# A change to a kernel

A Trainium2 kernel in raw Bass. Each change is traced through the code before it is run; then its result is given, and at the end why.

## The inputs

From the reference program:

~~~python
D_MODEL = 1024
BATCH = 1
SEQ = 256
DEPTH = 2
CHUNK = 64
N_EVEN = (DEPTH + 1) // 2
N_ODD = DEPTH // 2
EPS = 1e-6
NEG_INF = -1e30
HEAD_DIM = 64
A_HEADS = 8
A_KV_HEADS = 2
A_GROUP = A_HEADS // A_KV_HEADS
A_WINDOW = 128
A_WIN_CHUNKS = A_WINDOW // CHUNK
B_HEADS = 8
B_LEFT_CHUNKS = 8
B_MAX_REL = 256
A_Q_W = A_HEADS * HEAD_DIM
A_KV_W = A_KV_HEADS * HEAD_DIM
B_W = B_HEADS * HEAD_DIM
IN_W = A_Q_W + 2 * A_KV_W + 3 * B_W
IN_SPLITS = [A_Q_W, A_Q_W + A_KV_W, A_Q_W + 2 * A_KV_W, A_Q_W + 2 * A_KV_W + B_W, A_Q_W + 2 * A_KV_W + 2 * B_W]
MIX_W = A_Q_W + B_W
C_HEADS = 16
C_Q_LORA = 384
C_KV_LORA = 256
C_NOPE = 64
C_ROPE = 32
C_QK = C_NOPE + C_ROPE
C_V = 64
ROPE_THETA = 10000.0
Q_BLOCK = 128
D_FF = 2816
N_EXPERTS = 8
TOP_K = 2
EXPERT_FF = 3584
kernel_name = "hybrid_chunk_causal_swa_u2_mla_moe"
~~~

The reference program's inputs, by name, type and shape:

~~~text
x: float32 [1, 256, 1024]
ev_attn_norm: float32 [1, 1024]
ev_w_in: float32 [1, 1024, 2304]
ev_a_q_norm: float32 [1, 64]
ev_a_k_norm: float32 [1, 64]
ev_a_sinks: float32 [1, 8]
ev_b_q_norm: float32 [1, 64]
ev_b_k_norm: float32 [1, 64]
ev_b_rel_bias: float32 [1, 8, 513]
ev_w_out: float32 [1, 1024, 1024]
ev_ffn_norm: float32 [1, 1024]
ev_w_gate: float32 [1, 1024, 2816]
ev_w_up: float32 [1, 1024, 2816]
ev_w_down: float32 [1, 2816, 1024]
od_attn_norm: float32 [1, 1024]
od_w_dq: float32 [1, 1024, 384]
od_q_a_norm: float32 [1, 384]
od_w_uq: float32 [1, 384, 1536]
od_w_dkv: float32 [1, 1024, 288]
od_kv_a_norm: float32 [1, 256]
od_w_ukv: float32 [1, 256, 2048]
od_q_norm: float32 [1, 96]
od_k_norm: float32 [1, 96]
od_w_o: float32 [1, 1024, 1024]
od_ffn_norm: float32 [1, 1024]
od_router: float32 [1, 1024, 8]
od_e_gate: float32 [1, 8, 1024, 3584]
od_e_up: float32 [1, 8, 1024, 3584]
od_e_down: float32 [1, 8, 3584, 1024]
~~~

## The kernel

This version passes the check below. Parts that the changes do not touch are left out, as marked.

~~~python
from contextlib import ExitStack
import numpy as np
import concourse.bass as bass
from concourse import mybir
ALU = mybir.AluOpType
ACT = mybir.ActivationFunctionType
AX = mybir.AxisListType
F32 = mybir.dt.float32
F32R = mybir.dt.float32r
I32 = mybir.dt.int32
U32 = mybir.dt.uint32
P = 128
D = 1024
KD = D // P
SEQ = 256
TB = SEQ // P
CHUNK = 64
# ... lines 18 to 22 left out
MAX_REL = 256
C_HEADS, C_NOPE, C_ROPE, C_V = 16, 64, 32, 64
C_QK = C_NOPE + C_ROPE
Q_LORA, KV_LORA = 384, 256
# ... lines 27 to 32 left out
NW = 512
RING = 7
# ... lines 35 to 44 left out
CHUNKS = (2, 2, 2, 1)
A_Q, A_K, A_V, B_Q, B_K, B_V = 0, 512, 640, 768, 1280, 1792
C_ID, C_TRI, C_IOTA, C_DIST, C_MASK, C_ROT = 0, 128, 256, 384, 768, 1152
C_TOK = C_ROT + TB * 2 * C_ROPE
C_ALL = C_TOK + TB
G_FWD = {0: 0, 1: KD, 2: 2 * KD, 3: 3 * KD}
G_QA = 4 * KD
# ... lines 52 to 66 left out
def constants():
# ... lines 68 to 71 left out
    for b, at, keys in ((0, 0, P), (1, P, 2 * P)):
        q = (b * P + np.arange(P))[:, None]
        k = np.arange(keys)[None, :]
        qc, kc = q // CHUNK, k // CHUNK
# ... lines 76 to 86 left out
def plan(w):
    pieces, quarters = [], []
    def add(stage, src, nk, n, place, kind="", c=0):
# ... lines 90 to 93 left out
        pieces.append(dict(stage=stage, src=src, nk=nk, n=n, place=place, kind=kind, c=c, per=per,
                           q0=first, q1=len(quarters)))
# ... lines 96 to 115 left out
    for j, (stage, src, nk, n) in enumerate(small):
# ... lines 117 to 132 left out
def trunk(nc, a, out):
# ... lines 134 to 137 left out
    pieces, quarters = plan(weights)
# ... lines 139 to 147 left out
    stage_pieces = lambda s: [n for n, p in enumerate(pieces) if p["stage"] == s]
    with ExitStack() as ctx:
        def sb(name, shape, dt=F32):
            return ctx.enter_context(nc.sbuf_tensor(name, shape, dt))
        def sem(name):
            return ctx.enter_context(nc.semaphore(name))
# ... lines 154 to 165 left out
        cst = sb("cst", [P, C_ALL])
# ... lines 167 to 169 left out
        gq = sb("gq", [P, C_QK])
        gk = sb("gk", [P, C_QK])
        sinks = sb("sinks", [P, A_HEADS])
        eps = sb("eps", [P, 1])
        ss = sb("ss", [P, 68])
        rt = sb("rt", [P, 68])
        rinv = sb("rinv", [P, 68])
# ... lines 177 to 180 left out
        kr = sb("kr", [P, TB, C_ROPE])
        ident = cst[:, C_ID:C_ID + P]
        NORM = 66
        scratch = ring[:, 5:7, :].rearrange("p a b -> p (a b)")
        proj = scratch[:, 0:TB * IN_W].rearrange("p (t n) -> p t n", t=TB)
        kv = scratch[:, 0:4096].rearrange("p (t n) -> p t n", t=TB)
        qc = scratch[:, 4096:7168].rearrange("p (t n) -> p t n", t=TB)
        kbuf = scratch[:, 7168:7168 + KBUFS * TB * C_QK].rearrange("p (b t n) -> p b t n", b=KBUFS, t=TB)
        hf = h[:, :, :].rearrange("p t n -> p (t n)")
        gsf = gs[:, :, :].rearrange("p t n -> p (t n)")
        acf = act_t[:, :, :].rearrange("p t n -> p (t n)")
        qkT = hf[:, 0:1024].rearrange("p (b n) -> p b n", b=2)
# ... lines 193 to 199 stand in the diff
        lkv = gsf[:, 0:TB * (KV_LORA + C_ROPE)].rearrange("p (t n) -> p t n", t=TB)
        bank = [ctx.enter_context(nc.psum_tensor(f"bank{i}", [P, NW], F32)) for i in range(8)]
        arrived = [sem(f"arrived{i}") for i in range(RING)]
        first_arrived = [sem(f"first_arrived{j}") for j in range(4)]
        hi_ready = sem("hi_ready")
        lo_ready = sem("lo_ready")
        quarter_used = sem("quarter_used")
        x_loaded = [sem("x_loaded_0"), sem("x_loaded_1")]
        consts_loaded = sem("consts_loaded")
        tables_loaded = sem("tables_loaded")
        rows_loaded = sem("rows_loaded")
        gains_loaded = sem("gains_loaded")
# ... lines 212 to 221 left out
        hT_hi_ready = sem("hT_hi_ready")
        hT_lo_ready = sem("hT_lo_ready")
        copied_act = sem("copied_act")
        copied_dve = sem("copied_dve")
        x_added = sem("x_added")
        squared = sem("squared")
        head_ss = sem("head_ss")
# ... lines 229 to 235 stand in the diff
        braw_loaded = sem("braw_loaded")
        bias_ready = sem("bias_ready")
        k_ready = sem("k_ready")
        qk_turned = sem("qk_turned")
        qkT_ready = sem("qkT_ready")
        scored = sem("scored")
        max_ready = sem("max_ready")
# ... lines 243 to 255 left out
        lat_rinv = sem("lat_rinv")
# ... lines 257 to 259 left out
        lin = []
        na = nd = 0
        for s in ("in", "out", "dq", "dkv", "uq", "ukv", "o"):
            for j, n in enumerate(stage_pieces(s)):
                add = s in ("out", "o")
                na, nd = na + (not add), nd + (not add)
# ... lines 266 to 269 left out
        stage_lin = lambda s: [(i, c) for i, c in enumerate(lin) if c["stage"] == s]
# ... lines 271 to 337 left out
        placed = sem("placed")
        idx_ready = sem("idx_ready")
        idx_taken = sem("idx_taken")
        gate_taken = sem("gate_taken")
        gathered = sem("gathered")
        rows_turned = sem("rows_turned")
# ... lines 344 to 350 stand in the diff
        def _(sp):
            sp.dma_start(cst[:, 0:C_DIST], const[:, 0:C_DIST]).then_inc(consts_loaded, 16)
            for half in range(2):
                cols = slice(half * NW, (half + 1) * NW)
                sp.dma_start(xres[:, :, cols], x_in[0].rearrange("(t p) d -> p t d", p=P)[:, :, cols])\
                  .then_inc(x_loaded[half], 16)
                for j in (2 * half, 2 * half + 1):
                    sp.dma_start(ring[:, 0, j * QUARTER:(j + 1) * QUARTER].rearrange("p (k n) -> p k n", k=2),
                                 pieces[0]["src"][:, 2 * j:2 * j + 2, :]).then_inc(first_arrived[j], 16)
            for n, p in enumerate(pieces):
                if n == 0:
                    sp.dma_start(cst[:, C_DIST:], const[:, C_DIST:]).then_inc(tables_loaded, 16)
                    continue
                before = [m for m in range(n) if pieces[m]["place"] == p["place"]]
                if before:
                    sp.wait_ge(lo_ready, pieces[before[-1]]["q1"])
                if p["stage"] == "ffn" and p["place"] >= 5 and all(pieces[m]["stage"] != "ffn" for m in before):
                    sp.wait_ge(pv_done, HEADS0)
                dst = ring[:, p["place"], 0:p["nk"] * p["n"]].rearrange("p (k n) -> p k n", k=p["nk"])
                sp.dma_start(dst, p["src"]).then_inc(arrived[p["place"]], 16)
            def load(e, i, kind, c, part):
                at = sum(CHUNKS[:c]) * NW
                rows = D // CHUNKS[c]
                if kind == "down":
                    src = a["od_e_down"][0, bass.ds(e, 1), at + part * NW:at + (part + 1) * NW, :].rearrange(
                        "o (k p) n -> p (o k) n", p=P)
                else:
                    src = a["od_e_" + kind][0, bass.ds(e, 1), part * rows:(part + 1) * rows,
                                            at:at + CHUNKS[c] * NW].rearrange("o (k p) n -> p (o k) n", p=P)
                dst = ring[:, i % RING, :].rearrange("p (k n) -> p k n", k=src.shape[1])
                sp.dma_start(dst, src).then_inc(arrived[i % RING], 16)
            for i, (kind, c, part) in enumerate(order):
                if i < RING:
                    before = [m for m in range(len(pieces)) if pieces[m]["place"] == i]
                    sp.wait_ge(lo_ready, pieces[before[-1]]["q1"])
# ... lines 386 to 411 left out
        def experts_pe(pe, three, turn_norm):
# ... lines 413 to 447 left out
            def quarter(s, q):
# ... lines 449 to 451 left out
                for m in range(2):
                    wh, wl = (at[place_of(q)][:, 4 * m:4 * m + 4, :] for at in (e_hi_at, e_lo_at))
                    if kind == "down":
                        half = slice((4 * part + j) * P, (4 * part + j + 1) * P)
# ... lines 456 to 501 left out
        def _(pe):
# ... lines 503 to 507 left out
            def product(q, dst, s_hi, s_lo):
# ... lines 509 to 513 left out
                for k in range(k0, k0 + kn):
                    for t in range(TB):
                        for o in range(0, p["n"], NW):
                            m = min(NW, p["n"] - o)
                            at = (k - k0) * p["n"] + o
# ... lines 519 to 530 left out
            def turn_norm(n):
                for b in range(4):
# ... lines 533 to 536 left out
                    for kk in range(2):
                        for t in range(TB):
                            k = 2 * b + kk
                            at = kk * SEQ + t * P
                            mm = pe.transpose(bank[b][:, at:at + P], xres[:, t, k * P:(k + 1) * P], ident)
                    mm.then_inc(hT_turned, 1)
            def projection(stage, s_hi, s_lo):
                for i, c in stage_lin(stage):
                    if i >= 2:
                        prev = lin[i - 2]
                        pe.wait_ge(copied_act, prev["na"])
                        pe.wait_ge(copied_dve, prev["nd"])
                    p = pieces[c["piece"]]
                    for q in range(p["q0"], p["q1"]):
                        product(q, lambda t, half: bank[4 + 2 * (i % 2) + t], s_hi, s_lo)
            def attention(g0, g1):
                for i in range(g0, g1 + 5):
# ... lines 554 to 563 left out
                    if g0 <= j < g1:
# ... lines 565 to 569 left out
                        buf = qkT[0:w, j % 2, :]
# ... lines 571 to 590 left out
            def ffn():
                chunks = max(pieces[n]["c"] for n in stage_pieces("ffn")) + 1
                width = [min(NW, D_FF - c * NW) for c in range(chunks)]
                def turn(c):
                    pe.wait_ge(hidden_ready, c + 1)
                    for b in range(width[c] // P):
                        for t in range(TB):
                            at = (b % 2) * SEQ + t * P
# ... lines 599 to 620 left out
            pe.wait_ge(consts_loaded, 16)
            pe.wait_ge(gains_loaded, 16)
# ... lines 623 to 625 left out
            pe.wait_ge(queries_ready, 1)
# ... lines 627 to 632 left out
            projection("dq", sT(hT_hi), sT(hT_lo))
            projection("dkv", sT(hT_hi), sT(hT_lo))
            pe.wait_ge(copied_act, lin[stage_lin("dkv")[-1][0]]["na"])
            pe.wait_ge(copied_dve, lin[stage_lin("dkv")[-1][0]]["nd"])
            for k in range(5):
                for t in range(TB):
                    src = lat[:, t, k * P:(k + 1) * P] if k < 3 else lkv[:, t, (k - 3) * P:(k - 2) * P]
                    mm = pe.transpose(bank[k // 2][:, (k % 2) * SEQ + t * P:(k % 2) * SEQ + (t + 1) * P],
                                      src, ident)
            mm.then_inc(lat_turned, 1)
            pe.wait_ge(lat_lo, 5)
            projection("uq", sT(aT_hi), sT(aT_lo))
# ... lines 645 to 651 stand in the diff
            experts_pe(pe, three, turn_norm)
        def eights(ap):
            return ap.rearrange("p (a n) -> p a n", a=8)
        def experts_act(act, norm):
            act.wait_ge(gain_row_loaded, 32)
            act.activation(aT_hi[:, 0, 0:KD * N_EXP], router, ACT.Copy)\
               .then_inc(e_once, 1)
            norm(3)
            act.activation(rt[:, 0:1], eps[:, 0:1], ACT.Exp)
# ... lines 661 to 668 left out
            act.activation(gate_cur, gate_next, ACT.Copy).then_inc(gate_taken, 1)
# ... lines 670 to 677 left out
            act.wait_ge(quarter_used, NQ)
# ... lines 679 to 684 left out
            with act.Fori(0, slots) as s:
                def split(q):
# ... lines 687 to 690 left out
                    act.wait_ge(quarter_used, s * EQ + (NQ + same_place_before(q) + 1))
                    act.activation(e_hi_at[place_of(q)], eights(ring[:, i % RING, j * QUARTER:(j + 1) * QUARTER]),
                                   ACT.Copy).then_inc(hi_ready, 1)
                def turned(c):
# ... lines 695 to 698 left out
                for i, (kind, c, part) in enumerate(order):
# ... lines 700 to 704 left out
                    if kind == "gate" and whole:
                        act.wait_ge(quarter_used, s * EQ + (NQ + 4 * (i + 1)))
# ... lines 707 to 715 left out
                act.wait_ge(quarter_used, s * EQ + (NQ + EQ))
                act.wait_ge(gate_taken, s + 1)
                act.wait_ge(idx_taken, s + 1)
                for half in range(2):
                    o = act.activation(ye[:, half * NW:(half + 1) * NW], bank[4 + half][:, :], ACT.Copy,
                                       scale=gate_cur)
# ... lines 722 to 724 left out
                act.activation(gate_cur, gate_next, ACT.Copy).then_inc(gate_taken, 1)
        @block.scalar
        def _(act):
            step = [0]
            def link(ins):
                step[0] += 1
                ins.then_inc(act_step, 1)
                act.wait_ge(act_step, step[0])
            split = [0]
            def split_to(q1):
                while split[0] < min(q1, NQ):
                    q = split[0]
                    n, k0, kn = quarters[q]
                    p = pieces[n]
                    if n == 0:
                        act.wait_ge(first_arrived[q], 16)
                    elif k0 == 0:
                        act.wait_ge(arrived[p["place"]], 16 * (p["turn"] + 1))
                    if q >= SPLITS:
                        act.wait_ge(quarter_used, q - SPLITS + 1)
                    m = kn * p["n"]
                    at = k0 * p["n"]
                    act.activation(w_hi[:, q % SPLITS, 0:m], ring[:, p["place"], at:at + m], ACT.Copy)\
                       .then_inc(hi_ready, 1)
                    split[0] += 1
            def load_rows():
                for dst, keys in ((bias0, P), (bias1, 2 * P)):
                    src = bass.AP(a["ev_b_rel_bias"].tensor, MAX_REL + 1 - P,
                                  [[1, P], [2 * MAX_REL + 1, B_HEADS], [1, keys]])
                    act.dma_start(dst, src).then_inc(braw_loaded, 16)
                act.dma_start(sinks[:, :], a["ev_a_sinks"].to_broadcast([P, A_HEADS])).then_inc(rows_loaded, 16)
                act.dma_start(gq[:, :], a["od_q_norm"].to_broadcast([P, C_QK])).then_inc(rows_loaded, 16)
                act.dma_start(gk[:, :], a["od_k_norm"].to_broadcast([P, C_QK])).then_inc(rows_loaded, 16)
            def norm(n):
                if n == 0:
                    act.dma_start(g_rows[:, :], a["gains"]).then_inc(gains_loaded, 16)
# ... lines 761 to 764 left out
                for k in range(KD):
# ... lines 766 to 769 left out
                    act.activation(hT_hi[:, k, :], bank[k // 2][:, (k % 2) * SEQ:(k % 2 + 1) * SEQ], ACT.Copy,
                                   scale=g_cols[:, G_FWD[n] + k:G_FWD[n] + k + 1]).then_inc(hT_hi_ready, 1)
# ... lines 772 to 781 left out
                act.activation(rt[:, NORM:NORM + TB], ss[:, NORM:NORM + TB], ACT.Sqrt, bias=eps[:, 0:1],
                               scale=1.0 / D).then_inc(norm_sqrt, 1)
            def projection(stage, then=None):
                for i, c in stage_lin(stage):
                    p = pieces[c["piece"]]
                    for q in range(p["q0"], p["q1"]):
                        split_to(q + LEAD)
                    if not c["add"]:
                        act.wait_ge(quarter_used, p["q1"])
                        scale = 1.0
                        if stage in FACTOR:
                            col, ready, n = FACTOR[stage]
                            act.wait_ge(ready, n)
                            scale = rinv[:, col:col + 1]
                        act.activation(dest[stage](0, c["j"], c["n"]), bank[4 + 2 * (i % 2)][:, 0:c["n"]],
                                       ACT.Copy, scale=scale).then_inc(copied_act, 1)
                    if then is not None:
                        then(c["j"], lin[i])
            def attention(g0, g1):
                act.wait_ge(rows_loaded, 48)
                for i in range(g0, g1 + 5):
                    if i < g1:
                        w = sources(i)[3]
                        q_col, k_col = ((G_AQ, G_AK) if i < A_HEADS else (G_BQ, G_BK) if i < HEADS0
                                        else (G_CQ, G_CK))
                        act.wait_ge(qk_turned, i + 1)
                        for at, col in ((0, q_col), (SEQ, k_col)):
# ... lines 809 to 814 stand in the diff
                        b = j % 2
                        act.activation(sc[j % 3][:, 0:P], sc[j % 3][:, 0:P], ACT.Exp, bias=nmax[:, b, 0:1],
                                       accum_out=esum[:, b, 0:1])
                        e = act.activation(sc[j % 3][:, P:LANES], sc[j % 3][:, P:LANES], ACT.Exp, bias=nmax[:, b, 1:2],
                                           accum_out=esum[:, b, 1:2])
                        if j < A_HEADS:
                            e = act.activation(esum[:, b, 2:4], nmax[:, b, 0:2], ACT.Exp,
                                               bias=sinks[:, j:j + 1])
                        e.then_inc(exp_ready, 1)
                    j = i - 4
                    if g0 <= j < g1:
                        act.wait_ge(p_turned, j + 1)
                        act.activation(pT[:, j % 2, :], bank[4 + j % 2][:, 0:LANES], ACT.Copy)\
                           .then_inc(pT_ready, 1)
                    j = i - 5
# ... lines 830 to 835 stand in the diff
                    c = p["c"]
                    if p["kind"] == "down" and p["q1"] == pieces[stage_pieces("ffn")[-1]]["q1"]:
                        turned(c)
                    for q in range(p["q0"], p["q1"]):
                        split_to(q + LEAD)
                    if p["kind"] == "gate":
                        act.wait_ge(quarter_used, p["q1"])
                        act.wait_ge(rinv_ready, 2)
                        for t in range(TB):
                            s = act.activation(gs[:, t, 0:p["n"]], bank[gate_bank(c) + t][:, 0:p["n"]], ACT.Silu,
                                               scale=rinv[:, NORM + t:NORM + t + 1])
                        s.then_inc(silu_ready, 1)
                    if p["kind"] == "up" and c == 0 or p["kind"] == "down" and c < ffn_chunks - 2:
                        turned(c if p["kind"] == "up" else c + 1)
            ffn_chunks = (D_FF + NW - 1) // NW
            def turned(c):
# ... lines 852 to 857 left out
            def in_squares(j, chunk):
                if j in (1, 3):
                    act.wait_ge(copied_act, chunk["na"])
                    act.wait_ge(copied_dve, chunk["nd"])
                if j == 1:
                    for t in range(TB):
                        act.activation(hf[:, 640 * t:640 * t + 640], proj[:, t, 0:A_V], ACT.Square)\
                           .then_inc(squared, 1)
                if j == 2:
                    act.wait_ge(head_ss, 1)
                    act.activation(rt[:, 0:20], ss[:, 0:20], ACT.Sqrt, bias=eps[:, 0:1], scale=1.0 / HD)\
                       .then_inc(head_sqrt, 1)
                if j == 3:
                    for t in range(TB):
                        act.activation(hf[:, 1024 * t:1024 * t + 1024], proj[:, t, B_Q:B_V], ACT.Square)\
                           .then_inc(squared, 1)
                if j == 4:
                    act.wait_ge(head_ss, 2)
                    act.activation(rt[:, 20:52], ss[:, 20:52], ACT.Sqrt, bias=eps[:, 0:1], scale=1.0 / HD)\
                       .then_inc(head_sqrt, 1)
# ... lines 878 to 886 left out
            for k in range(5):
                col = G_QA + k
                act.activation(aT_hi[:, k, :], bank[k // 2][:, (k % 2) * SEQ:(k % 2 + 1) * SEQ], ACT.Copy,
                               scale=g_cols[:, col:col + 1]).then_inc(lat_hi, 1)
            act.wait_ge(copied_dve, lin[stage_lin("dkv")[-1][0]]["nd"])
            act.wait_ge(copied_act, lin[stage_lin("dkv")[-1][0]]["na"])
            for t in range(TB):
                act.activation(hf[:, 0:Q_LORA], lat[:, t, :], ACT.Square, accum_out=ss[:, 2 + t:3 + t])
                link(act.activation(hf[:, 384:384 + KV_LORA], lkv[:, t, 0:KV_LORA], ACT.Square,
                                    accum_out=ss[:, 4 + t:5 + t]))
                link(act.activation(hf[:, 0:C_ROPE], lkv[:, t, KV_LORA:], ACT.Square,
                                    accum_out=ss[:, 64 + t:65 + t]))
            act.activation(rt[:, 2:4], ss[:, 2:4], ACT.Sqrt, bias=eps[:, 0:1], scale=1.0 / Q_LORA)
# ... lines 900 to 942 stand in the diff
            dve.wait_ge(e_once, 1)
            dve.tensor_tensor(aT_lo[:, 0, 0:KD * N_EXP], router, aT_hi[:, 0, 0:KD * N_EXP].bitcast(F32), ALU.subtract)
            norm(3)
            for t in range(TB):
                o = dve.scalar_tensor_tensor(h[:, t, :], xres[:, t, :], rinv[:, NORM + t:NORM + t + 1], acf[:, 0:D],
                                             ALU.mult, ALU.mult)
# ... lines 949 to 1012 left out
            def take_gathered(first):
                for m in range(2):
                    dve.wait_ge(e_hi, first + m)
                    dve.tensor_tensor(hT_lo[:, 4 * m:4 * m + 4, 0:CAP],
                                      bank[1 + 2 * m][:, :].rearrange("p (a n) -> p a n", a=4),
                                      hT_hi[:, 4 * m:4 * m + 4, 0:CAP].bitcast(F32), ALU.subtract).then_inc(e_lo, 1)
            take_gathered(1)
            for q in range(AHEAD):
                i, j = q // 4, q % 4
                dve.wait_ge(hi_ready, NQ + q + 1)
                dve.tensor_tensor(e_lo_at[q], eights(ring[:, i, j * QUARTER:(j + 1) * QUARTER]),
                                  e_hi_at[q].bitcast(F32), ALU.subtract).then_inc(lo_ready, 1)
            with dve.Fori(0, slots) as s:
                def split(q):
                    i, j = q // 4, q % 4
                    dve.wait_ge(hi_ready, s * EQ + (NQ + q + 1))
                    dve.tensor_tensor(e_lo_at[place_of(q)], eights(ring[:, i % RING, j * QUARTER:(j + 1) * QUARTER]),
                                      e_hi_at[place_of(q)].bitcast(F32), ALU.subtract).then_inc(lo_ready, 1)
                def turned(c):
                    dve.wait_ge(e_aT_hi, s * NCH + (c + 1))
                    for part in range(CHUNKS[c]):
                        at = slice(part * NW, (part + 1) * NW)
# ... lines 1035 to 1037 left out
                for i, (kind, c, part) in enumerate(order):
# ... lines 1039 to 1043 left out
                    if kind == "up" and whole:
                        dve.wait_ge(quarter_used, s * EQ + (NQ + 4 * (i + 1)))
                        dve.wait_ge(e_silu, s * NCH + (c + 1))
                        for m in range(CHUNKS[c]):
                            at = slice(m * NW, (m + 1) * NW)
# ... lines 1049 to 1068 left out
        def _(dve):
            step = [0]
# ... lines 1071 to 1074 left out
            def link(ins):
                step[0] += 1
                ins.then_inc(dve_step, 1)
                dve.wait_ge(dve_step, step[0])
            split = [0]
            def split_to(q1):
                while split[0] < min(q1, NQ):
                    q = split[0]
                    n, k0, kn = quarters[q]
                    p = pieces[n]
                    m = kn * p["n"]
                    at = k0 * p["n"]
                    dve.wait_ge(hi_ready, q + 1)
                    dve.tensor_tensor(w_lo[:, q % SPLITS, 0:m], ring[:, p["place"], at:at + m],
                                      w_hi[:, q % SPLITS, 0:m].bitcast(F32), ALU.subtract).then_inc(lo_ready, 1)
                    split[0] += 1
            def norm(n):
# ... lines 1092 to 1099 left out
                for k in range(KD):
# ... lines 1101 to 1103 left out
                    dve.scalar_tensor_tensor(hT_lo[:, k, :], bank[k // 2][:, (k % 2) * SEQ:(k % 2 + 1) * SEQ],
                                             g_cols[:, G_FWD[n] + k:G_FWD[n] + k + 1], hT_hi[:, k, :].bitcast(F32),
                                             ALU.mult, ALU.subtract).then_inc(hT_lo_ready, 1)
                dve.wait_ge(norm_sqrt, n + 1)
                dve.reciprocal(rinv[:, NORM:NORM + TB], rt[:, NORM:NORM + TB]).then_inc(rinv_ready, 1)
                dve.wait_ge(rinv_ready, n + 1)
            def projection(stage, then=None):
                for i, c in stage_lin(stage):
                    p = pieces[c["piece"]]
                    for q in range(p["q0"], p["q1"]):
                        split_to(q + LEAD)
                    dve.wait_ge(quarter_used, p["q1"])
                    if not c["add"]:
                        d, src = dest[stage](1, c["j"], c["n"]), bank[5 + 2 * (i % 2)][:, 0:c["n"]]
                        if stage in FACTOR:
                            col = FACTOR[stage][0] + 1
                            o = dve.tensor_scalar(d, src, rinv[:, col:col + 1], None, ALU.mult)
                        else:
                            o = dve.tensor_copy(d, src)
                        o.then_inc(copied_dve, 1)
                        if then is not None:
                            then(c["j"])
                    else:
                        for t in range(TB):
                            xs = xres[:, t, c["j"] * NW:(c["j"] + 1) * NW]
                            dve.tensor_tensor(xs, xs, bank[4 + 2 * (i % 2) + t][:, :], ALU.add).then_inc(x_added, 1)
            def attention(g0, g1):
                dve.wait_ge(rows_loaded, 48)
                dve.wait_ge(tables_loaded, 16)
                for i in range(g0, g1 + 5):
# ... lines 1134 to 1141 left out
                    if score:
# ... lines 1143 to 1148 left out
                        else:
                            if j < HEADS0:
                                dve.wait_ge(bias_ready, 1)
                                dve.wait_ge(head_rinv, 1)
# ... lines 1153 to 1174 left out
                    if score:
                        most = mark(dve.tensor_reduce(mj[:, 1:2], sj[:, P:LANES], AX.X, ALU.max))
                    if norm_:
                        dve.tensor_scalar(pn[:, n % 2, P:LANES], sn[:, P:LANES], den[:, n % 2, 1:2], None, ALU.mult)\
                           .then_inc(p_ready, 1)
                    if score:
                        dve.wait_ge(dve_step, most)
                        if j < A_HEADS:
                            dve.tensor_scalar(nmax[:, j % 2, 0:2], mj, sinks[:, j:j + 1], -1.0, ALU.max, ALU.mult)\
                               .then_inc(max_ready, 1)
                        else:
                            dve.tensor_scalar(nmax[:, j % 2, 0:2], mj, -1.0, None, ALU.mult).then_inc(max_ready, 1)
                    j = i - 5
                    if g0 <= j < g1:
# ... lines 1189 to 1194 stand in the diff
                for m in range(min(NW, D_FF - c * NW) // (2 * P)):
                    two = lambda b: b[:, 2 * m:2 * m + 2, :].rearrange("p a n -> p (a n)")
                    o = dve.tensor_tensor(two(aT_lo), bank[2 * (c % 2) + m][:, :], two(aT_hi).bitcast(F32),
                                          ALU.subtract)
                o.then_inc(aT_lo_ready, 1)
            def ffn():
                for n in stage_pieces("ffn"):
                    p = pieces[n]
                    c = p["c"]
                    if p["kind"] == "down" and n == stage_pieces("ffn")[-1]:
                        turned(c)
                    for q in range(p["q0"], p["q1"]):
                        split_to(q + LEAD)
                    if p["kind"] == "up":
                        dve.wait_ge(quarter_used, p["q1"])
# ... lines 1210 to 1217 left out
                dve.wait_ge(quarter_used, p["q1"])
                for half in range(2):
                    for t in range(TB):
                        xs = xres[:, t, half * NW:(half + 1) * NW]
                        dve.tensor_tensor(xs, xs, bank[4 + 2 * t + half][:, :], ALU.add).then_inc(x_added, 1)
            dve.memset(eps[:, :], EPS).then_inc(eps_set, 1)
# ... lines 1224 to 1226 left out
            dve.wait_ge(consts_loaded, 16)
            norm(0)
            def in_sums(j):
                if j == 1:
                    for t in range(TB):
                        dve.wait_ge(squared, t + 1)
# ... lines 1233 to 1235 left out
                    o.then_inc(head_ss, 1)
                if j == 2:
                    dve.wait_ge(head_sqrt, 1)
# ... lines 1239 to 1243 left out
                    o.then_inc(queries_ready, 1)
                if j == 3:
                    for t in range(TB):
                        dve.wait_ge(squared, TB + t + 1)
# ... lines 1248 to 1250 left out
                    o.then_inc(head_ss, 1)
                if j == 4:
                    dve.wait_ge(head_sqrt, 2)
                    dve.reciprocal(rinv[:, 20:52], rt[:, 20:52]).then_inc(head_rinv, 1)
            projection("in", in_sums)
            attention(0, HEADS0)
            projection("out")
# ... lines 1258 to 1260 left out
            projection("dq")
            projection("dkv")
            for k in range(5):
                dve.wait_ge(lat_hi, min(5, 2 * (k // 2) + 2))
                col = G_QA + k
                dve.scalar_tensor_tensor(aT_lo[:, k, :], bank[k // 2][:, (k % 2) * SEQ:(k % 2 + 1) * SEQ],
# ... lines 1267 to 1337 stand in the diff
                return pool.tensor_tensor(dst.unsqueeze(2), tmp[:, :, 4:5], tmp[:, :, 5:6], ALU.add)
            def make_k(c):
                if c >= KBUFS:
# ... lines 1341 to 1357 stand in the diff
            pool.dma_start(router.rearrange("p (k e) -> p k e", e=N_EXP),
                           a["od_router"][0].rearrange("(k p) e -> p k e", p=P)).then_inc(gain_row_loaded, 16)
            def gather():
                pool.indirect_dma_start(he, None, h_rows, bass.IndirectOffsetOnAxis(ap=idx_next, axis=0))\
                    .then_inc(gathered, 16)
            link(pool.memset(zero_u, 0))
# ... lines 1364 to 1418 left out
~~~

## The check

Each version is built for the chip and then run in the instruction-level simulator with its race detector on. The run must end, and the outputs must be finite and agree with the reference within bounds. A version can fail by a data race, a semaphore race, a deadlock, NaN or inf, wrong values, a read of memory that it has not written, or a refusal by the build. The simulator fills memory that was never written with NaN and refuses most reads of bytes that still belong to an earlier tile.

## Change 1, to the kernel above

~~~diff
--- before.py
+++ after.py
@@ -193,7 +193,10 @@
         sc = [hf[:, 1024:1024 + LANES], hf[:, 1024 + LANES:1024 + 2 * LANES], acf[:, 0:LANES]]
         pn = gsf[:, 0:2 * LANES].rearrange("p (b n) -> p b n", b=2)
         pT = y[:, 0:2 * LANES].rearrange("p (b n) -> p b n", b=2)
-        kr_t = acf[:, 0:2 * C_ROPE].rearrange("p (m n) -> p m n", m=4)
+        turned_k = acf[:, 0:TB * C_ROPE].rearrange("p (t n) -> p t n", t=TB)
+        turned_q = acf.rearrange("p (t h n) -> p t h n", t=TB, h=C_HEADS)
+        rope_q, rope_k = (y[:, c:c + 2 * TB * C_ROPE].rearrange("p (t n) -> p t n", t=TB)
+                          for c in (TB * Q_LORA, TB * Q_LORA + 2 * TB * C_ROPE))
         bias0 = scratch[:, 4608:4608 + B_HEADS * P].rearrange("p (h n) -> p h n", h=B_HEADS)
         bias1 = scratch[:, 5632:5632 + 2 * B_HEADS * P].rearrange("p (h n) -> p h n", h=B_HEADS)
         lat = y[:, 0:TB * Q_LORA].rearrange("p (t n) -> p t n", t=TB)
@@ -229,7 +232,7 @@
         head_sqrt = sem("head_sqrt")
         head_rinv = sem("head_rinv")
         queries_ready = sem("queries_ready")
-        rotated_pool = sem("rotated_pool")
+        ropes_set = sem("ropes_set")
         dve_rinv = sem("dve_rinv")
         pool_step = sem("pool_step")
         normed_pool = sem("normed_pool")
@@ -344,7 +347,7 @@
         y_ready = sem("y_ready")
         scattered = sem("scattered")
         FACTOR = {"in": (NORM, rinv_ready, 1), "dq": (NORM, rinv_ready, 3), "dkv": (NORM, rinv_ready, 3),
-                  "uq": (2, lat_rinv, 1), "ukv": (4, lat_rinv, 1)}
+                  "uq": (2, lat_rinv, 1), "ukv": (64, lat_rinv, 2)}
         X_ADDS = {0: 0, 1: 4, 2: 8, 3: 12}
         block = ctx.enter_context(nc.Block())
         @block.sync
@@ -645,7 +648,6 @@
             projection("ukv", lambda k, t: aT_hi[:, 3 + k, t * P:(t + 1) * P],
                        lambda k, t: aT_lo[:, 3 + k, t * P:(t + 1) * P])
             pe.wait_ge(queries_ready, 2)
-            pe.wait_ge(rotated_pool, 1)
             attention(HEADS0, HEADS)
             pe.wait_ge(o_lo, HEADS)
             projection("o", sT(hT_hi), sT(hT_lo))
@@ -809,6 +811,10 @@
                             o = act.activation(qkT[0:w, i % 2, at:at + SEQ], bank[i % 2][0:w, at:at + SEQ],
                                                ACT.Copy, scale=g_cols[0:w, col:col + 1])
                         o.then_inc(qkT_ready, 1)
+                    if g0 and i == g0 + 1:
+                        act.wait_ge(head_ss, 5)
+                        act.activation(rt[:, 40:64], ss[:, 40:64], ACT.Sqrt, bias=eps[:, 0:1], scale=1.0 / C_QK)\
+                           .then_inc(head_sqrt, 1)
                     j = i - 2
                     if g0 <= j < g1:
                         act.wait_ge(max_ready, j + 1)
@@ -830,6 +836,8 @@
                     if g0 <= j < g1:
                         act.wait_ge(pv_done, j + 1)
                         act.activation(o_place(hT_hi, j), o_psum(j), ACT.Copy).then_inc(o_hi, 1)
+                    if g0 and i > g1:
+                        split_to(pieces[stage_pieces("o")[0]]["q0"] + i - g1)
             def ffn():
                 for n in stage_pieces("ffn"):
                     p = pieces[n]
@@ -900,43 +908,50 @@
             act.activation(rt[:, 4:6], ss[:, 4:6], ACT.Sqrt, bias=eps[:, 0:1], scale=1.0 / KV_LORA)\
                .then_inc(lat_ss, 1)
             projection("uq")
+            act.wait_ge(lat_rinv, 2)
+            first_ukv = pieces[stage_pieces("ukv")[0]]["q0"]
+            split_to(first_ukv + 3)
             act.wait_ge(copied_dve, lin[stage_lin("uq")[-1][0]]["nd"])
             act.wait_ge(copied_act, lin[stage_lin("uq")[-1][0]]["na"])
-            for dst, src in ((hf[:, 0:16 * C_QK], qc[:, 0, :]), (gsf[:, 0:10 * C_QK], qc[:, 1, 0:10 * C_QK]),
-                             (y[:, 0:6 * C_QK], qc[:, 1, 10 * C_QK:])):
-                act.activation(dst, src, ACT.Square).then_inc(squared, 1)
-            def key_squares(j, chunk):
-                act.wait_ge(copied_act, chunk["na"])
-                act.wait_ge(copied_dve, chunk["nd"])
+            act.activation(hf[:, 0:16 * C_QK], qc[:, 0, :], ACT.Square).then_inc(squared, 1)
+            for i, c in stage_lin("ukv"):
+                j = c["j"]
+                act.wait_ge(quarter_used, first_ukv + j + 1)
+                act.activation(kv[:, 0, j * NW:(j + 1) * NW], bank[4 + 2 * (i % 2)][:, :], ACT.Copy,
+                               scale=rinv[:, 64:65]).then_inc(copied_act, 1)
                 if j == 0:
-                    act.wait_ge(head_ss, 3)
+                    split_to(first_ukv + 4)
+                    act.activation(gsf[:, 0:10 * C_QK], qc[:, 1, 0:10 * C_QK], ACT.Square).then_inc(squared, 1)
+                    act.activation(y[:, 0:6 * C_QK], qc[:, 1, 10 * C_QK:], ACT.Square).then_inc(squared, 1)
+                act.wait_ge(copied_act, c["na"])
+                act.wait_ge(copied_dve, c["nd"])
                 for t in range(TB):
                     nope = kv[:, t, j * NW:(j + 1) * NW].rearrange("p (h n) -> p h n", h=4)[:, :, 0:C_NOPE]
-                    at = (2 * j + t) * 4 * C_NOPE
+                    at = 1536 + t * 4 * C_NOPE if j == 0 else (2 * (j - 1) + t) * 4 * C_NOPE
+                    if j == 1 and t == 0:
+                        act.wait_ge(head_ss, 3)
                     o = act.activation(hf[:, at:at + 4 * C_NOPE].rearrange("p (h n) -> p h n", h=4), nope,
                                        ACT.Square)
                 o.then_inc(squared, 1)
-            projection("ukv", key_squares)
-            act.wait_ge(head_ss, 4)
-            act.activation(rt[:, 0:64], ss[:, 0:64], ACT.Sqrt, bias=eps[:, 0:1], scale=1.0 / C_QK)\
-               .then_inc(head_sqrt, 1)
+                if j == 1:
+                    act.wait_ge(head_ss, 4)
+                    act.activation(rt[:, 0:40], ss[:, 0:40], ACT.Sqrt, bias=eps[:, 0:1], scale=1.0 / C_QK)\
+                       .then_inc(head_sqrt, 1)
             attention(HEADS0, HEADS)
             projection("o")
             experts_act(act, norm)
-        def rope(eng, t, buf, link):
+        def rope(eng, v, turned, table, link):
             half = C_ROPE // 2
-            v = qc[:, t, :].rearrange("p (h n) -> p h n", n=C_QK)
-            vr = v[:, :, C_NOPE:]
-            link(eng.tensor_tensor(vr, vr, gq[:, C_NOPE:].unsqueeze(1).to_broadcast([P, C_HEADS, C_ROPE]), ALU.mult))
-            cos, sin = (cst[:, C_ROT + 64 * t + c:C_ROT + 64 * t + c + 16].unsqueeze(1).to_broadcast(
-                [P, C_HEADS, half]) for c in (0, C_ROPE))
-            q1, q2 = v[:, :, C_NOPE:C_NOPE + half], v[:, :, C_NOPE + half:]
-            tmp = buf.rearrange("p (m h n) -> p m h n", m=4, h=C_HEADS)
-            for m, (u, w) in enumerate(((q1, cos), (q2, sin), (q2, cos), (q1, sin))):
-                o = eng.tensor_tensor(tmp[:, m], u, w, ALU.mult)
+            heads = [P, C_HEADS, half]
+            o = None
+            for at in (0, half):
+                o = eng.tensor_tensor(turned[:, :, at:at + half], v[:, :, half - at:C_ROPE - at],
+                                      table[:, C_ROPE + at:C_ROPE + at + half].unsqueeze(1).to_broadcast(heads),
+                                      ALU.mult)
             link(o)
-            eng.tensor_tensor(q1, tmp[:, 0], tmp[:, 1], ALU.subtract)
-            return eng.tensor_tensor(q2, tmp[:, 2], tmp[:, 3], ALU.add)
+            link(eng.tensor_tensor(v, v, table[:, 0:C_ROPE].unsqueeze(1).to_broadcast([P, C_HEADS, C_ROPE]),
+                                   ALU.mult))
+            return eng.tensor_tensor(v, v, turned, ALU.add)
         def experts_dve(dve, norm, link):
             R = lambda i: route[:, i, :].rearrange("p (t e) -> p t e", e=N_EXP)
             dve.wait_ge(gain_row_loaded, 32)
@@ -1189,6 +1204,8 @@
                         dve.wait_ge(o_hi, j + 1)
                         dve.tensor_tensor(o_place(hT_lo, j), o_psum(j), o_place(hT_hi, j).bitcast(F32),
                                           ALU.subtract).then_inc(o_lo, 1)
+                    if g0 and i > g1:
+                        split_to(pieces[stage_pieces("o")[0]]["q0"] + i - g1)
             ffn_chunks = (D_FF + NW - 1) // NW
             def turned(c):
                 dve.wait_ge(aT_hi_ready, c + 1)
@@ -1267,71 +1284,106 @@
                                          g_cols[:, col:col + 1], aT_hi[:, k, :].bitcast(F32), ALU.mult,
                                          ALU.subtract).then_inc(lat_lo, 1)
             dve.wait_ge(lat_ss, 1)
-            dve.reciprocal(rinv[:, 2:6], rt[:, 2:6]).then_inc(lat_rinv, 1)
-            dve.wait_ge(lat_rinv, 1)
-            for t in range(TB):
-                cos, sin = (cst[:, C_ROT + 64 * t + c:C_ROT + 64 * t + c + 16] for c in (0, C_ROPE))
-                src = lkv[:, t, KV_LORA:]
-                dve.wait_ge(gains_loaded, 16)
-                link(dve.tensor_tensor(src, src, gk[:, C_NOPE:], ALU.mult))
-                k1, k2 = src[:, 0:16], src[:, 16:32]
-                for m, (u, v) in enumerate(((k1, cos), (k2, sin), (k2, cos), (k1, sin))):
-                    o = dve.tensor_tensor(kr_t[:, m, :], u, v, ALU.mult)
-                link(o)
-                dve.tensor_tensor(kr[:, t, 0:16], kr_t[:, 0, :], kr_t[:, 1, :], ALU.subtract)
-                link(dve.tensor_tensor(kr[:, t, 16:32], kr_t[:, 2, :], kr_t[:, 3, :], ALU.add))
+            dve.reciprocal(rinv[:, 2:4], rt[:, 2:4]).then_inc(lat_rinv, 1)
+            dve.reciprocal(rinv[:, 64:66], rt[:, 4:6]).then_inc(lat_rinv, 1)
+            dve.wait_ge(lat_rinv, 2)
+            src = lkv[:, :, KV_LORA:]
+            half = C_ROPE // 2
+            dve.wait_ge(ropes_set, 1)
+            for at in (0, half):
+                dve.tensor_tensor(turned_k[:, :, at:at + half], src[:, :, half - at:C_ROPE - at],
+                                  rope_k[:, :, C_ROPE + at:C_ROPE + at + half], ALU.mult)
+            link(dve.tensor_tensor(kr[:, :, :], src, rope_k[:, :, 0:C_ROPE], ALU.mult))
+            link(dve.tensor_tensor(kr[:, :, :], kr[:, :, :], turned_k, ALU.add))
             projection("uq")
-            dve.wait_ge(squared, 5)
-            rope(dve, 0, acf, link).then_inc(queries_ready, 1)
-            def key_sums(j):
-                if j == 0:
-                    dve.tensor_reduce(ss[:, 0:16], hf[:, 0:1536].rearrange("p (h n) -> p h n", n=C_QK),
-                                      AX.X, ALU.add).then_inc(head_ss, 1)
-                    dve.wait_ge(squared, 7)
-                    dve.tensor_reduce(ss[:, 16:26], gsf[:, 0:10 * C_QK].rearrange("p (h n) -> p h n", n=C_QK),
-                                      AX.X, ALU.add)
-                    dve.tensor_reduce(ss[:, 26:32], y[:, 0:6 * C_QK].rearrange("p (h n) -> p h n", n=C_QK),
-                                      AX.X, ALU.add)
-                dve.wait_ge(squared, 8 + j)
+            first_ukv = pieces[stage_pieces("ukv")[0]]["q0"]
+            split_to(first_ukv + 3)
+            def key_sum(j):
                 for t in range(TB):
-                    at = (2 * j + t) * 4 * C_NOPE
-                    o = dve.tensor_reduce(ss[:, 32 + 16 * t + 4 * j:36 + 16 * t + 4 * j],
+                    at = 1536 + t * 4 * C_NOPE if j == 0 else (2 * (j - 1) + t) * 4 * C_NOPE
+                    col = 32 + 4 * t if j == 0 else 40 + 12 * t + 4 * (j - 1)
+                    o = dve.tensor_reduce(ss[:, col:col + 4],
                                           hf[:, at:at + 4 * C_NOPE].rearrange("p (h n) -> p h n", n=C_NOPE),
                                           AX.X, ALU.add)
-                if j == 3:
-                    link(o)
-                    for t in range(TB):
-                        o = dve.tensor_scalar(ss[:, 32 + 16 * t:48 + 16 * t], ss[:, 32 + 16 * t:48 + 16 * t],
-                                              ss[:, 64 + t:65 + t], None, ALU.add)
-                    o.then_inc(head_ss, 1)
-            projection("ukv", key_sums)
+                return o
+            def key_value_out(j):
+                i, c = stage_lin("ukv")[j]
+                dve.wait_ge(quarter_used, first_ukv + j + 1)
+                dve.tensor_scalar(kv[:, 1, j * NW:(j + 1) * NW], bank[5 + 2 * (i % 2)][:, :], rinv[:, 65:66], None,
+                                  ALU.mult).then_inc(copied_dve, 1)
+            def turn_queries(t):
+                dve.wait_ge(squared, 5 + 2 * t)
+                v = qc[:, t, :].rearrange("p (h n) -> p h n", n=C_QK)[:, :, C_NOPE:]
+                return rope(dve, v, turned_q[:, t], rope_q[:, t, :], link)
+            dve.wait_ge(squared, 5)
+            dve.wait_ge(copied_act, lin[stage_lin("uq")[-1][0]]["na"])
+            turn_queries(0)
+            key_value_out(0)
+            split_to(first_ukv + 4)
+            dve.tensor_reduce(ss[:, 0:16], hf[:, 0:1536].rearrange("p (h n) -> p h n", n=C_QK), AX.X, ALU.add)\
+               .then_inc(head_ss, 1)
+            key_value_out(1)
+            dve.wait_ge(squared, 7)
+            dve.tensor_reduce(ss[:, 16:26], gsf[:, 0:10 * C_QK].rearrange("p (h n) -> p h n", n=C_QK), AX.X, ALU.add)
+            dve.tensor_reduce(ss[:, 26:32], y[:, 0:6 * C_QK].rearrange("p (h n) -> p h n", n=C_QK), AX.X, ALU.add)
+            dve.wait_ge(squared, 8)
+            link(key_sum(0))
+            for t in range(TB):
+                o = dve.tensor_scalar(ss[:, 32 + 4 * t:36 + 4 * t], ss[:, 32 + 4 * t:36 + 4 * t], ss[:, 64 + t:65 + t],
+                                      None, ALU.add)
+            o.then_inc(head_ss, 1)
+            key_value_out(2)
             dve.wait_ge(head_sqrt, 3)
-            dve.reciprocal(rinv[:, 32:64], rt[:, 32:64]).then_inc(head_rinv, 1)
+            dve.reciprocal(rinv[:, 32:40], rt[:, 32:40]).then_inc(head_rinv, 1)
             dve.reciprocal(rinv[:, 0:32], rt[:, 0:32]).then_inc(dve_rinv, 1)
+            turn_queries(1).then_inc(queries_ready, 1)
             dve.wait_ge(dve_rinv, 1)
-            link(dve.tensor_scalar(rinv[:, 0:32], rinv[:, 0:32], C_QK ** -0.5, None, ALU.mult))
+            dve.tensor_scalar(rinv[:, 0:32], rinv[:, 0:32], C_QK ** -0.5, None, ALU.mult)
+            key_value_out(3)
+            for j in range(1, 4):
+                dve.wait_ge(squared, 8 + j)
+                o = key_sum(j)
+            link(o)
+            for t in range(TB):
+                o = dve.tensor_scalar(ss[:, 40 + 12 * t:52 + 12 * t], ss[:, 40 + 12 * t:52 + 12 * t],
+                                      ss[:, 64 + t:65 + t], None, ALU.add)
+            o.then_inc(head_ss, 1)
+            dve.wait_ge(head_sqrt, 4)
+            dve.reciprocal(rinv[:, 40:64], rt[:, 40:64]).then_inc(head_rinv, 1)
             attention(HEADS0, HEADS)
             projection("o")
             experts_dve(dve, norm, link)
         @block.gpsimd
         def _(pool):
+            step = [0]
+            def link(ins):
+                step[0] += 1
+                ins.then_inc(pool_step, 1)
+                pool.wait_ge(pool_step, step[0])
             pool.wait_ge(tables_loaded, 16)
             pool.wait_ge(braw_loaded, 32)
             for raw, c0, keys in ((bias0, C_MASK, P), (bias1, C_MASK + P, 2 * P)):
                 m = cst[:, c0:c0 + keys][:, ::-1].unsqueeze(1).to_broadcast([P, B_HEADS, keys])
                 o = pool.tensor_tensor(raw, raw, m, ALU.add)
             o.then_inc(bias_ready, 1)
+            pool.wait_ge(consts_loaded, 16)
+            pool.wait_ge(rows_loaded, 48)
+            half = C_ROPE // 2
+            cos_sin = cst[:, C_ROT:C_TOK].rearrange("p (t n) -> p t n", t=TB)
+            for table, gains in ((rope_q, gq), (rope_k, gk)):
+                for at, of in ((0, 0), (half, half), (C_ROPE, half), (C_ROPE + half, 0)):
+                    g = gains[:, C_NOPE + of:C_NOPE + of + half].unsqueeze(1).to_broadcast([P, TB, half])
+                    o = pool.tensor_tensor(table[:, :, at:at + half], cos_sin[:, :, at:at + half], g, ALU.mult)
+                link(o)
+                o = pool.tensor_scalar(table[:, :, C_ROPE:C_ROPE + half], table[:, :, C_ROPE:C_ROPE + half], -1.0, None,
+                                       ALU.mult)
+            o.then_inc(ropes_set, 1)
             pool.wait_ge(head_rinv, 1)
             for t in range(TB):
                 v = proj[:, t, B_K:B_V].rearrange("p (h n) -> p h n", n=HD)
                 r = rinv[:, 28 + 16 * t:36 + 16 * t]
                 o = pool.tensor_tensor(v, v, r.unsqueeze(2).to_broadcast([P, B_HEADS, HD]), ALU.mult)
             o.then_inc(normed_pool, 1)
-            step = [0]
-            def link(ins):
-                step[0] += 1
-                ins.then_inc(pool_step, 1)
-                pool.wait_ge(pool_step, step[0])
             def row_sum(dst, src, tmp):
                 link(pool.tensor_tensor(tmp[:, :, 0:4], src[:, :, 0:4], src[:, :, 4:8], ALU.add))
                 link(pool.tensor_tensor(tmp[:, :, 4:6], tmp[:, :, 0:2], tmp[:, :, 2:4], ALU.add))
@@ -1341,17 +1393,16 @@
                     pool.wait_ge(qk_turned, HEADS0 + c - KBUFS + 1)
                 b = (HEADS0 + c) % KBUFS
                 for t in range(TB):
-                    r = rinv[:, 32 + 16 * t + c:33 + 16 * t + c]
+                    col = 32 + 4 * t + c if c < 4 else 40 + 12 * t + c - 4
+                    r = rinv[:, col:col + 1]
                     pool.tensor_scalar(kbuf[:, b, t, 0:C_NOPE], kv[:, t, c * 128:c * 128 + C_NOPE], r, None,
                                        ALU.mult)
                     o = pool.tensor_scalar(kbuf[:, b, t, C_NOPE:], kr[:, t, :], r, None, ALU.mult)
                 o.then_inc(k_ready, 1)
-            pool.wait_ge(rows_loaded, 48)
-            pool.wait_ge(squared, 7)
-            rope(pool, 1, scratch[:, 7168:8192], link).then_inc(rotated_pool, 1)
-            pool.wait_ge(rotated_pool, 1)
             pool.wait_ge(head_rinv, 2)
             for c in range(C_HEADS):
+                if c == 4:
+                    pool.wait_ge(head_rinv, 3)
                 make_k(c)
             pool.wait_ge(pv_done, HEADS)
             pool.dma_start(acf[:, 0:D], a["od_ffn_norm"].to_broadcast([P, D])).then_inc(gain_row_loaded, 16)
~~~

### Trace

1. The hunks, in the diff's order.
   - Buffers: `kr_t` goes. `turned_k` = acf[0:64], `turned_q` = acf as [2,16,32], `rope_q` = y[768:896], `rope_k` = y[896:1024].
   - Semaphore `rotated_pool` goes and `ropes_set` comes.
   - FACTOR for ukv: column 64, `lat_rinv` 2.
   - PE: drops the `rotated_pool` wait.
   - ACT attention: waits `head_ss` 5 and takes the sqrt of 40:64 after the copies of i = g0+1. It also splits "o" quarters early, for i > g1.
   - ACT tail: ukv loop written out. Query and key squares go to hf, gsf and y; sqrt covers 0:40.
   - `rope`: two turned products, one in-place product, one add.
   - DVE attention: the same early "o" splits.
   - DVE tail: key rope from tables, interleaved ukv copies, sums, query ropes and reciprocals.
   - Pool: `link` moves up, tables are built, the query rope goes, `make_k` takes new columns and waits `head_rinv` 3 at c = 4.

2. Tables. Pool waits `tables_loaded` (which brings `cst[:, C_DIST:]`, so C_ROT too) and `rows_loaded` 48 (gq, gk). The pairs (0,0), (16,16), (32,16), (48,0) give cos·g1, cos·g2, sin·g2, sin·g1, and columns 32:48 are then negated after `link(o)`. The rope gives q1·g1·cos − q2·g2·sin in the first half and q2·g2·cos + q1·g1·sin in the second. This is the old rotation if columns 16:32 and 48:64 of each C_ROT row repeat cos and sin; the lines of `constants` are left out. The last negation raises `ropes_set`, and DVE waits it before the first read of either table.

3. Could the tables be overwritten in y before use? The printed y users, `lat` and the later `pT`, stop at 768 (2·LANES taken as 768), and the squares at 576. The scratch that `norm` squares into, and the declared width of y, are in left-out lines, so nothing is concluded from them.

4. Does the rope order its own in-place steps? `link(o)` follows both turned products before `tensor_tensor(v, v, ...)`, and a second `link` precedes the add. `turned_k` is read by an add that is linked before `turned_q` overwrites acf. `turn_queries(1)` alone raises `queries_ready` (to 2), and `turn_queries(0)` lies earlier on the same queue. The Trainium skill's Vector engine page warns that a same-engine read after write needs a wait; each such pair here has one.

5. Columns. Key sums use 32+4t for j = 0 and 40+12t+4(j−1) after it: j = 1, t = 0 gives 40:44, and j = 3, t = 1 gives 60:64. `make_k` reads 32+4t+c for c < 4 and 40+12t+c−4 from 4 on: c = 15, t = 1 gives 63. These agree. The ukv latent factors move to 64:66, so the reciprocal over 0:32 cannot spoil the ukv scale; NORM = 66 stays clear.

6. Counts. `squared`: four from "in", 5 hf, 6 gsf, 7 y, then 8 to 11 for j = 0..3. DVE waits 5, 7, 8 and 9 to 11. `head_ss`: 3 query reduction, 4 first keys, 5 the others. `head_sqrt`: 3 and 4. `head_rinv`: 2 and 3. Each of these has one incrementing engine, so no count is met by a foreign increment.

7. Can the tail deadlock? At j = 1 ACT waits `head_ss` 4; DVE needs `squared` 8 for it, raised at j = 0, and `key_value_out(1)` comes before. PE chunk 2 needs the j = 0 copies, chunk 3 the j = 1 copies. For j = 2 ACT needs `key_value_out(2)`, issued before the DVE wait on `head_sqrt` 3. For j = 3 it needs `key_value_out(3)`, after that sqrt, which ACT has already issued. DVE then waits `head_sqrt` 4, which ACT issues at i = 17 after `qk_turned` 18; on the printed lines that asks for keys c = 0 and 1, and Pool has them from `head_rinv` 2. No cycle shows. One quarter per ukv piece fits 2·512 = 1024 elements.

8. Early "o" splits: q0+1 at i = g1+1, q0+4 at i = g1+4. At i = g1+3 ACT waits `quarter_used` q0+3−SPLITS, which is at most q0 when SPLITS is at least 3; its value is left out. At i = g1+4 the last `o_hi` is already issued ahead of the split. No fault is shown.

9. hf inside the tail. The query squares fill 0:1536. j = 0 keys go to 1536:2048. j = 1 goes to 0:512 after `head_ss` 3, j = 2 to 512:1024, j = 3 to 1024:1536. These reuses are guarded. gsf[0:960] covers lkv, but DVE's key rope precedes the uq copies that ACT waits on.

10. Is hf guarded on entry to attention? `qkT = hf[:, 0:1024]`, so for i = 16 ACT writes hf[0:512] and for i = 17 hf[512:1024]. Those are the bytes of the j = 1 and j = 2 key squares, which DVE reads in `key_sum(1)` and `key_sum(2)`. Previously ACT waited `head_ss` 4, raised after all key sums, before `attention`. Now ACT before attention has waited only `head_ss` 4 in its new meaning, the j = 0 sums. The new wait, `act.wait_ge(head_ss, 5)`, stands after the `qkT` copies of i = g0+1 = 17, so both buffers are already written.

11. Does `qk_turned` bring the order? ACT waits `qk_turned` 17. PE reaches those transposes after `queries_ready` 2 (from `turn_queries(1)`) and after the ukv products. Keys come from Pool after `head_rinv` 2. On DVE the order is `head_rinv` 2, `turn_queries(1)`, `key_value_out(3)`, then `key_sum(1..3)`. Every one of those signals, `copied_dve` for j = 3 included, precedes the sums. The only signals after the sums are `dve_step` from `link(o)`, `head_ss` 5 and `head_rinv` 3. The last cannot guard it: it needs `head_sqrt` 4, which ACT issues after both copies.

12. Some PE attention waits are left out. They could restore the order only through `head_ss` 5 or that private step count, and no printed line waits on either before the transposes. Each engine has its own stream and meets others only through semaphores, as the Trainium skill's architecture page states. So the ACT write of hf[0:512] and the DVE read of the same bytes are unordered; i = 17 against `key_sum(2)` is the same. j = 3 squares (1024:1536) meet only `sc`, whose score writes come after the sums on DVE's own queue, behind the `dve_step` wait of `link(o)`.

13. After that: `pT` over y[0:768] is written well after `head_ss` 5, and `pn` in gsf is written by DVE, which also did the gsf reduction and has since passed the wait of `link(key_sum(0))`. kbuf no longer shares bytes with a Pool rope buffer. These close.

14. Weighing: the counts, columns and rotation hold on the printed lines. The fault is the `head_ss` 5 wait placed after the two `qkT` copies, which leaves a write after read between ACT and DVE without order on any schedule. The detector should report it before values matter. The remaining doubt lies in unprinted PE waits. The forecast is a data race on hf.

Verdict before the run: it fails with a data race (chance of passing: 17 in 100).

### Result

The version failed with a data race.

~~~text
RaceCondition: Single-core race (core 0)
WRITE(h) without proper synchronization with prior op READ(h) which is DVE instruction #375, but this WRITE is only synchronized with DVE instructions through #374.
Prior Instruction I-5787 : DVE TensorReduce wait:S[squared]>=9 out=[dt.float32@ss_set+40:[[68, 128], [1, 4]]] in=[dt.float32@h_set:[[2048, 128], [64, 4], [1, 64]]] op=AluOpType.add axis=AxisListType.X 
Current Instruction I-4373 : ACT Activation wait:S[qk_turned]>=17 out=[dt.float32@h_set:[[2048, 96], [1, 256]]] in=[dt.float32@bank0_set:[[512, 96], [1, 256]], 0, dt.float32@g_cols_set+41:[[43, 96], [1, 1]], 0] func=ActivationFunctionType.Copy 
~~~

## Trying a fix

Trace steps 10 to 12 found it: ACT I-4373, waiting `qk_turned` 17, writes `hf[:, 0:256]` on 96 partitions, while DVE I-5787, waiting `squared` 9, reads within `hf[:, 0:512]` in `key_sum(1)`. `head_ss` 5 must precede both `qkT` copies.

~~~diff
--- before.py
+++ after.py
@@ -813,5 +813,4 @@
                         o.then_inc(qkT_ready, 1)
                     if g0 and i == g0 + 1:
-                        act.wait_ge(head_ss, 5)
                         act.activation(rt[:, 40:64], ss[:, 40:64], ACT.Sqrt, bias=eps[:, 0:1], scale=1.0 / C_QK)\
                            .then_inc(head_sqrt, 1)
@@ -938,4 +937,5 @@
                     act.activation(rt[:, 0:40], ss[:, 0:40], ACT.Sqrt, bias=eps[:, 0:1], scale=1.0 / C_QK)\
                        .then_inc(head_sqrt, 1)
+            act.wait_ge(head_ss, 5)
             attention(HEADS0, HEADS)
             projection("o")
~~~

The wait now follows ACT's last key squares and precedes every `qkT` copy, so all key sums are finished. DVE needs only `squared` 11, `head_sqrt` 3 and `quarter_used` for its fifth `head_ss`, all obtainable before ACT enters attention, so no cycle arises and no count changes. The later square root remains covered. The main risk is a second race hidden by the first, in a left-out PE or DVE attention line or in the early "o" splits. Chance of passing: 83 in 100.

The patched version passed the check.

The pass confirms that the wait closes the race and that the tail neither deadlocks nor shows a hidden race; no chip ran it. It cures the fault but gives up the overlap of the i = 16 and 17 copies with the key sums. "must precede" is stricter than needed: with the squares where they are, a signal raised after `key_sum(1)` would do for the copies of i = 16, and one raised after `key_sum(2)` for those of i = 17. "every `qkT` copy" means `attention(HEADS0, HEADS)` alone. "DVE needs only" omits, for example, `copied_act`, `ropes_set` and `lat_ss`, all obtainable.

## Why change 1 failed

Before the change, ACT waited for `head_ss` 4, raised after all key sums, ahead of attention; change 1 gave that count to the j = 0 sums alone. The deciding rule, from the skill's architecture page, is that engines synchronize only through semaphores. A chip could therefore overwrite squares before they are summed, giving wrong key norms (not run).

The trace in hindsight. Steps 10 and 11 decided it, and the message confirms both the pair and the missing order. One statement is false as worded: step 11's "The only signals after the sums are" `dve_step`, `head_ss` 5 and `head_rinv` 3. DVE's attention also raises, among others, `max_ready`, `p_ready` and `o_lo` later on the same queue; none can guard the copies of i = 16 and 17, so the finding stands. Step 12's doubt about unprinted PE waits is settled for i = 16. The message does not name the i = 17 pair against `key_sum(2)`, and it was not run alone; the one wait in the patched version orders both. Steps 2, 3 and 8 rested partly on left-out lines.

To carry over. When a semaphore count is split into more stages and its wait moves later, list every buffer the old wait protected, and check each read or write of them that now comes before the new wait: another signal must order it, or it must not need the order.
